# A change to a kernel

A Trainium2 kernel in Tile. Each change is traced through the code before it is run; then its result is given, and at the end why.

## The inputs

From the reference program:

~~~python
D_MODEL = 1024
BATCH = 1
SEQ = 512
DEPTH = 2
N_EVEN = (DEPTH + 1) // 2
N_ODD = DEPTH // 2
NORM_EPS = 1e-6
SSD_HEAD_DIM = 64
SSD_HEADS = 16
SSD_GROUPS = 2
SSD_HEADS_PER_GROUP = SSD_HEADS // SSD_GROUPS
SSD_STATE = 128
SSD_CHUNK = 128
CONV_WIDTH = 4
D_SSM = SSD_HEADS * SSD_HEAD_DIM
CONV_DIM = D_SSM + 2 * SSD_GROUPS * SSD_STATE
GLA_HEADS = 4
GLA_KEY_DIM = D_MODEL // 2
GLA_VAL_DIM = D_MODEL
GLA_HEAD_K = GLA_KEY_DIM // GLA_HEADS
GLA_HEAD_V = GLA_VAL_DIM // GLA_HEADS
GLA_GATE_RANK = 16
GLA_GATE_NORM = 16.0
GLA_CHUNK = 64
IN_SIZES = (D_SSM, CONV_DIM, SSD_HEADS, GLA_KEY_DIM, GLA_KEY_DIM, GLA_VAL_DIM, GLA_VAL_DIM, GLA_GATE_RANK)
IN_COLS = sum(IN_SIZES)
MIX_WIDTH = D_SSM + GLA_VAL_DIM
MLA_HEADS = 16
MLA_NOPE = 64
MLA_ROPE = 32
MLA_V = 64
MLA_Q_RANK = 384
MLA_KV_RANK = 256
ROPE_THETA = 10000.0
ATTN_BLOCK = 128
FFN_HIDDEN = -(-(8 * D_MODEL) // (3 * 256)) * 256
kernel_name = 'hybrid_ssd_gla_mla_trunk'
~~~

The reference program's inputs, by name, type and shape:

~~~text
x: float32 [1, 512, 1024]
mix_norm_even: float32 [1, 1024]
w_in_even: float32 [1, 1024, 5664]
conv_w: float32 [1, 4, 1536]
conv_b: float32 [1, 1536]
dt_bias: float32 [1, 16]
a_log: float32 [1, 16]
d_skip: float32 [1, 16]
ssd_norm: float32 [1, 1024]
gla_gk_w2: float32 [1, 16, 512]
gla_gk_b: float32 [1, 512]
gla_norm: float32 [1, 256]
w_out_even: float32 [1, 2048, 1024]
mix_norm_odd: float32 [1, 1024]
w_dqkv: float32 [1, 1024, 672]
q_lora_norm: float32 [1, 384]
w_uq: float32 [1, 384, 1536]
kv_lora_norm: float32 [1, 256]
w_ukv: float32 [1, 256, 2048]
q_nope_norm: float32 [1, 64]
q_rope_norm: float32 [1, 32]
k_nope_norm: float32 [1, 64]
k_rope_norm: float32 [1, 32]
w_o_mla: float32 [1, 1024, 1024]
ffn_norm: float32 [2, 1024]
w_gate: float32 [2, 1024, 2816]
w_up: float32 [2, 1024, 2816]
w_down: float32 [2, 2816, 1024]
~~~

## The kernel

This version passes the check below. Parts that the changes do not touch are left out, as marked.

~~~python
from contextlib import ExitStack
import concourse.bass as bass
import concourse.tile as tile
from concourse import mybir
from concourse.masks import make_identity
from concourse._compat import with_exitstack
F32 = mybir.dt.float32
F32R = mybir.dt.float32r
I32 = mybir.dt.int32
AF = mybir.ActivationFunctionType
ALU = mybir.AluOpType
AX = mybir.AxisListType
PSUM = bass.MemoryType.PSUM
DRAM = bass.MemoryType.DRAM
P = 128
T = 512
D = 1024
KD = 8
HID = 2816
KH = HID // P
EPS = 1e-6
AHEAD = 200
PV = {}
_n = 0
for _name, _cols in (
    ("n_even", 8), ("n_odd", 8), ("n_ffn", 16), ("ssd_norm", 8), ("gla_norm", 2),
    ("conv_w", 48), ("conv_b", 12), ("d_skip", 8), ("gk_b", 4), ("q_lora", 3),
    ("kv_lora", 2), ("q_gain", 1), ("k_gain", 1),
):
    PV[_name] = _n
    _n += _cols
NPV = _n
@with_exitstack
def kernel_body(ctx: ExitStack, tc: tile.TileContext, A, yT, stop=99):
    nc = tc.nc
    V, S, G, E = nc.vector, nc.scalar, nc.gpsimd, nc.tensor
    const = ctx.enter_context(tc.tile_pool(name="const", bufs=1))
    res = ctx.enter_context(tc.tile_pool(name="res", bufs=1))
    wp = ctx.enter_context(tc.tile_pool(name="wp", bufs=3))
    pacc = ctx.enter_context(tc.tile_pool(name="pacc", bufs=5, space=PSUM))
    paux = ctx.enter_context(tc.tile_pool(name="paux", bufs=3, space=PSUM))
    dpool = ctx.enter_context(tc.tile_pool(name="dpool", bufs=1, space=DRAM))
    cnt = [0]
    def nm(s):
        cnt[0] += 1
        return f"{s}_{cnt[0]}"
    def acc():
        return pacc.tile([P, T], F32, tag="acc", name=nm("acc"))
    def aux():
        return paux.tile([P, T], F32, tag="aux", name=nm("aux"))
    X = []
    for c in range(KD):
        t = res.tile([P, T], F32, tag=f"x{c}", name=f"x{c}")
        nc.sync.dma_start(t, A["xT"][c * P:(c + 1) * P, :])
        X.append(t)
    pv = const.tile([P, NPV], F32, name="pv")
    nc.scalar.dma_start(pv, A["pv"])
    def col(name, i=0, lo=0, hi=P):
        j = PV[name] + i
        return pv[lo:hi, j:j + 1]
    ident = const.tile([P, P], F32, name="ident")
    make_identity(nc, ident)
    ones = const.tile([P, 32], F32, name="ones")
    G.memset(ones, 1.0)
    sel = const.tile([P, 4, P], F32, name="sel")
# ... lines 66 to 68 left out
    tri = const.tile([P, P], F32, name="tri")
# ... lines 70 to 72 left out
    tri_i = const.tile([P, P], I32, name="tri_i")
# ... lines 74 to 76 left out
    def split(raw_ap, th, tl, bufs, pool):
        hi = pool.tile([P, T], F32R, tag=th, name=nm(th), bufs=bufs)
        lo = pool.tile([P, T], F32R, tag=tl, name=nm(tl), bufs=bufs)
        S.copy(hi, raw_ap)
        V.tensor_tensor(lo, raw_ap, hi.bitcast(F32), ALU.subtract)
        return hi, lo
    def weight(src, kc, m):
        with tc.high_priority(offset=AHEAD):
            return weight_now(src, kc, m)
    def weight_now(src, kc, m):
        raw = wp.tile([P, KD * P], F32, tag="wraw", name=nm("wraw"), bufs=2)
        r = raw[:, :kc * m]
        nc.sync.dma_start(r.rearrange("p (k m) -> p k m", k=kc), src)
        hi = wp.tile([P, KD * P], F32R, tag="whi", name=nm("whi"))
        lo = wp.tile([P, KD * P], F32R, tag="wlo", name=nm("wlo"))
        S.copy(hi[:, :kc * m], r)
        V.tensor_tensor(lo[:, :kc * m], r, hi.bitcast(F32)[:, :kc * m], ALU.subtract)
        return (hi[:, :kc * m].rearrange("p (k m) -> p k m", k=kc),
                lo[:, :kc * m].rearrange("p (k m) -> p k m", k=kc))
    def mm3(out, ah, al, bh, bl, first, last):
        E.matmul(out, ah, bh, start=first, stop=False)
        E.matmul(out, ah, bl, start=False, stop=False)
        E.matmul(out, al, bh, start=False, stop=last)
    def dense(ps, w, xs):
        n = len(xs)
        for k, (xh, xl) in enumerate(xs):
            mm3(ps, w[0][:, k, :], w[1][:, k, :], xh, xl, k == 0, k == n - 1)
    def rsqrt(pool, m, shape, tag):
        h = pool.tile(shape, I32, tag=tag + "i", name=nm(tag + "i"), bufs=1)
        y = pool.tile(shape, F32, tag=tag + "y", name=nm(tag + "y"), bufs=1)
        t = pool.tile(shape, F32, tag=tag + "t", name=nm(tag + "t"), bufs=1)
        V.tensor_scalar(h, m.bitcast(I32), 1, None, ALU.logical_shift_right)
        V.tensor_scalar(y.bitcast(I32), h, -1.0, float(0x5F3759DF), ALU.mult, ALU.add)
        for _ in range(3):
            V.tensor_tensor(t, y, y, ALU.mult)
            V.scalar_tensor_tensor(t, m, -0.5, t, ALU.mult, ALU.mult)
            V.scalar_tensor_tensor(y, t, 1.5, y, ALU.add, ALU.mult)
        return y
    def rstd(ssq, n, pool, tag):
        ps = aux()
        for c in range(4):
            E.matmul(ps[32 * c:32 * c + 32, :P], ones, ssq[:, c * P:(c + 1) * P],
                     start=True, stop=True)
        m = const.tile([P, P], F32, tag="rs_m", name=nm("rs_m"))
        V.tensor_scalar(m, ps[:, :P], 1.0 / n, EPS, ALU.mult, ALU.add)
        y = rsqrt(const, m, [P, P], "rs")
        pb = aux()
        for c in range(4):
            E.matmul(pb[:, c * P:(c + 1) * P], sel[:, c, :], y, start=True, stop=True)
        R = pool.tile([P, T], F32, tag=tag, name=nm(tag), bufs=1)
        S.copy(R, pb)
        return R
    class Norm:
        def __init__(self, gain, off, pool=res):
            self.gain, self.off, self.pool = gain, off, pool
            self.parts = []
            self.ssq = None
        def add(self, c):
            x = X[c]
            hi = self.pool.tile([P, T], F32R, tag=f"xh{c}", name=nm("xh"))
            lo = self.pool.tile([P, T], F32R, tag=f"xl{c}", name=nm("xl"))
            g = col(self.gain, self.off + c)
            S.activation(hi, x, AF.Copy, scale=g)
            V.scalar_tensor_tensor(lo, x, g, hi.bitcast(F32), ALU.mult, ALU.subtract)
            self.parts.append((hi, lo))
            sq = res.tile([P, T], F32, tag="sq", name=nm("sq"), bufs=2)
            S.activation(sq, x, AF.Square)
            if self.ssq is None:
                self.ssq = sq
            else:
                s2 = res.tile([P, T], F32, tag="ssq", name=nm("ssq"), bufs=2)
                V.tensor_tensor(s2, self.ssq, sq, ALU.add)
                self.ssq = s2
        def done(self):
            self.R = rstd(self.ssq, D, res, "R")
            return self.R
    def tok_scalar(R):
        ps = aux()
        for c in range(4):
            E.transpose(ps[:, c * P:(c + 1) * P], R[:, c * P:(c + 1) * P], ident)
        r = const.tile([P, 4], F32, tag="rtok", name=nm("rtok"))
        V.tensor_copy(r, ps.rearrange("p (c x) -> p c x", c=4)[:, :, 0])
        return r
    def gate(pool, tag, ps, R, bufs):
        h = pool.tile([P, T], F32, tag="cva", name=nm(tag + "h"), bufs=2)
        V.scalar_tensor_tensor(h, ps, 0.5, R, ALU.mult, ALU.mult)
        t = pool.tile([P, T], F32, tag="cvt", name=nm(tag + "t"), bufs=2)
        S.activation(t, h, AF.Tanh)
        g = pool.tile([P, T], F32, tag=tag, name=nm(tag), bufs=bufs)
        V.scalar_tensor_tensor(g, t, 1.0, h, ALU.add, ALU.mult)
        return g
# ... lines 168 to 170 left out
    R = nrm.done()
    xp = nrm.parts
    def out_round(r, parts, nxt=None):
        for m2 in range(4):
            w = weight(A["w_out"][r, m2], 4, 256)
            for j in range(2):
                m = 2 * m2 + j
                ps = acc()
                dense(ps, (w[0][:, :, j * P:(j + 1) * P], w[1][:, :, j * P:(j + 1) * P]), parts)
                V.tensor_tensor(X[m], X[m], ps, ALU.add)
                if nxt is not None:
                    nxt.add(m)
    ffn_norm = Norm("n_ffn", 0)
    mixp = tc.tile_pool(name="mixp", bufs=8)
    mix = mixp.__enter__()
    def to_parts(src):
        return split(src, "mxh", "mxl", 5, mix)
    with tc.tile_pool(name="gkp", bufs=1) as gkp:
        rtok = tok_scalar(R)
        w = weight(A["w_dtgk"], KD, 48)
        ps = acc()
        dense(ps[:48], w, xp)
        dg = gkp.tile([48, T], F32, name="dg")
        V.tensor_tensor(dg, ps[:48], R[:48], ALU.mult)
        w2 = gkp.tile([48, T], F32, name="w2")
        nc.scalar.dma_start(w2[32:48, :], A["gk_w2"])
        dtb = gkp.tile([P, 16], F32, name="dtb")
        nc.scalar.dma_start(dtb, A["dt_bias"].partition_broadcast(P))
        alog = gkp.tile([P, 16], F32, name="alog")
        nc.scalar.dma_start(alog, A["a_log"].partition_broadcast(P))
        rmask = gkp.tile([P, T], F32, name="rmask")
        G.memset(rmask, 1.0)
        G.memset(rmask.rearrange("p (c j) -> p c j", c=8)[:, :, 0:1], 0.0)
        gcum = gkp.tile([P, 4, T], F32, name="gcum")
        with tc.tile_pool(name="gkt", bufs=1) as gkt:
            ga = gkt.tile([P, 4, T], F32, name="ga")
            gm = gkt.tile([P, 4, T], F32, name="gm")
            for h in range(4):
                ps = aux()
                E.matmul(ps, w2[32:48, h * P:(h + 1) * P], dg[32:48, :], start=True, stop=True)
                S.activation(ga[:, h, :], ps, AF.Abs, bias=col("gk_b", h))
                V.tensor_scalar(gm[:, h, :], ps, col("gk_b", h), 0.0, ALU.add, ALU.min)
            ge = gkt.tile([P, 4, T], F32, name="ge")
            S.activation(ge, ga, AF.Exp, scale=-1.0)
            S.activation(ga, ge, AF.Ln, bias=1.0)
            V.tensor_tensor(gm, gm, ga, ALU.subtract)
            for h in range(4):
                V.tensor_tensor_scan(gcum[:, h, :], rmask, gm[:, h, :], 0.0, ALU.mult, ALU.add)
        ps = aux()
        for c in range(4):
            E.transpose(ps[:, 16 * c:16 * c + 16], dg[0:16, c * P:(c + 1) * P], ident[0:16, 0:16])
        dr = gkp.tile([P, 4, 16], F32, name="dr")
        V.tensor_tensor(dr, ps[:, :64].rearrange("p (c h) -> p c h", c=4),
                        dtb.unsqueeze(1).to_broadcast([P, 4, 16]), ALU.add)
        da = gkp.tile([P, 4, 16], F32, name="da")
        S.activation(da, dr, AF.Abs)
        S.activation(da, da, AF.Exp, scale=-1.0)
        db = gkp.tile([P, 4, 16], F32, name="db")
        V.tensor_scalar(db, da, 2.0, None, ALU.add)
        V.reciprocal(db, db)
        V.tensor_tensor(da, da, db, ALU.mult)
        V.tensor_tensor(db, da, da, ALU.mult)
        dp = gkp.tile([P, 4, 16], F32, name="dp")
        V.tensor_scalar(dp, db, 1.0 / 15, None, ALU.mult)
        for n in (13, 11, 9, 7, 5, 3):
            V.scalar_tensor_tensor(dp, dp, 1.0 / n, db, ALU.add, ALU.mult)
        V.scalar_tensor_tensor(dp, dp, 1.0, da, ALU.add, ALU.mult)
        V.tensor_scalar(dr, dr, 0.0, None, ALU.max)
        dt = gkp.tile([P, 4, 16], F32, name="dt")
        V.scalar_tensor_tensor(dt, dp, 2.0, dr, ALU.mult, ALU.add)
        av = gkp.tile([P, 16], F32, name="av")
        S.activation(av, alog, AF.Exp)
        at = gkp.tile([P, 4, 16], F32, name="at")
        V.scalar_tensor_tensor(at, dt, -1.0, av.unsqueeze(1).to_broadcast([P, 4, 16]),
                               ALU.mult, ALU.mult)
        ps = aux()
        for c in range(4):
            E.matmul(ps[:16, c * P:(c + 1) * P], at[:, c, :], tri, start=True, stop=True)
        acf = gkp.tile([16, T], F32, name="acf")
        V.tensor_copy(acf, ps[:16])
        acd = dpool.tile([16, T], F32, name="acd")
        nc.sync.dma_start(acd, acf)
        ps = aux()
        for c in range(4):
            E.transpose(ps[:, 16 * c:16 * c + 16], acf[:, c * P:(c + 1) * P], ident[0:16, 0:16])
        act = gkp.tile([P, 4, 16], F32, name="act")
        V.tensor_copy(act, ps[:, :64].rearrange("p (c h) -> p c h", c=4))
        with tc.tile_pool(name="ssd", bufs=2) as sp:
            cw = sp.tile([P, 60], F32, name="cw", bufs=1)
            j = PV["conv_w"]
            V.tensor_scalar(cw, pv[:, j:j + 60], 0.5, None, ALU.mult)
            def conv(i, tag, bufs):
                w = weight(A["w_xbc"][i], KD, P)
                ps = acc()
                dense(ps, w, xp)
                xpad = sp.tile([P, T + 3], F32, tag="xpad", name=nm("xpad"))
                G.memset(xpad[:, 0:3], 0.0)
                V.tensor_tensor(xpad[:, 3:], ps, R, ALU.mult)
                a = sp.tile([P, T], F32, tag="cva", name=nm("cva"))
                S.activation(a, xpad[:, 3:], AF.Identity, bias=cw[:, 48 + i:49 + i],
                             scale=cw[:, 36 + i:37 + i])
                for k in range(3):
                    V.scalar_tensor_tensor(a, xpad[:, k:k + T], cw[:, 12 * k + i:12 * k + i + 1], a,
                                           ALU.mult, ALU.add)
                t = sp.tile([P, T], F32, tag="cvt", name=nm("cvt"))
                S.activation(t, a, AF.Tanh)
                o = sp.tile([P, T], F32, tag=tag, name=nm(tag), bufs=bufs)
                V.scalar_tensor_tensor(o, t, 1.0, a, ALU.add, ALU.mult)
                return o
            def group(g):
                bT = conv(8 + g, "bT", 1)
                cT = conv(10 + g, "cT", 2)
                ps = aux()
                for c in range(4):
                    E.matmul(ps[:, c * P:(c + 1) * P], bT[:, c * P:(c + 1) * P],
                             cT[:, c * P:(c + 1) * P], start=True, stop=True)
                cb = sp.tile([P, 4, P], F32, tag="cb", name=nm("cb"))
                V.tensor_tensor(cb, ps.rearrange("p (c l) -> p c l", c=4),
                                tri.unsqueeze(1).to_broadcast([P, 4, P]), ALU.mult)
                ps = aux()
                for c in range(3):
                    E.transpose(ps[:, c * P:(c + 1) * P], bT[:, c * P:(c + 1) * P], ident)
                btok = sp.tile([P, 3, P], F32, tag="btok", name=nm("btok"))
                S.copy(btok, ps[:, :3 * P].rearrange("p (c l) -> p c l", c=3))
                return cb, cT, btok
            def z_gate(f):
                w = weight(A["w_z"][f], KD, P)
                ps = acc()
                dense(ps, w, xp)
                return gate(sp, "z", ps, R, 2)
            def core(f, xs, zg, cb, cT, btok):
                acb = sp.tile([P, 2, T], F32, tag="acb", name=nm("acb"))
                nc.sync.dma_start(acb, acd[2 * f:2 * f + 2, :].partition_broadcast(P))
                last = acb.rearrange("p h (c l) -> p c h l", c=4)[:, :, :, P - 1]
                te = sp.tile([P, 3, 2], F32, tag="te", name=nm("te"))
                V.tensor_tensor(te, last[:, 0:3, :], act[:, 0:3, 2 * f:2 * f + 2], ALU.subtract)
                S.activation(te, te, AF.Exp)
                cd = sp.tile([P, 2, 2], F32, tag="cd", name=nm("cd"))
                S.activation(cd, last[:, 1:3, :], AF.Exp)
                mt = sp.tile([P, 2, 4, P], F32, tag="mt", name=nm("mt"))
                for h in range(2):
                    for c in range(4):
                        V.tensor_scalar(mt[:, h, c, :], acb[:, h, c * P:(c + 1) * P],
                                        act[:, c, 2 * f + h:2 * f + h + 1], 0.0,
                                        ALU.subtract, ALU.min)
                S.activation(mt, mt, AF.Exp)
                for h in range(2):
                    V.tensor_tensor(mt[:, h], mt[:, h], cb, ALU.mult)
                ea = sp.tile([P, 3 * P], F32, tag="ea", name=nm("ea"))
                for h in range(2):
                    S.activation(ea[64 * h:64 * h + 64, :], acb[64 * h:64 * h + 64, h, P:], AF.Exp)
                ps = aux()
                for c in range(4):
                    E.transpose(ps[:, c * P:(c + 1) * P], xs[:, c * P:(c + 1) * P], ident)
                xdt = sp.tile([P, 4, 2, 64], F32, tag="xdt", name=nm("xdt"))
                V.tensor_tensor(xdt, ps.rearrange("p (c h e) -> p c h e", c=4, h=2),
                                dt[:, :, 2 * f:2 * f + 2].unsqueeze(3).to_broadcast([P, 4, 2, 64]),
                                ALU.mult)
                xde = sp.tile([P, 3, 2, 64], F32, tag="xde", name=nm("xde"), bufs=1)
                V.tensor_tensor(xde, xdt[:, 0:3], te.unsqueeze(3).to_broadcast([P, 3, 2, 64]),
                                ALU.mult)
                pst = aux()
                for c in range(3):
                    E.matmul(pst[:, c * P:(c + 1) * P], btok[:, c, :],
                             xde[:, c].rearrange("p h e -> p (h e)"), start=True, stop=True)
                hs = sp.tile([P, 3, P], F32, tag="hs", name=nm("hs"), bufs=1)
                S.copy(hs[:, 0, :], pst[:, 0:P])
                for c in (1, 2):
                    for h in range(2):
                        V.scalar_tensor_tensor(hs[:, c, 64 * h:64 * h + 64],
                                               hs[:, c - 1, 64 * h:64 * h + 64],
                                               cd[:, c - 1, h:h + 1],
                                               pst[:, c * P + 64 * h:c * P + 64 * h + 64],
                                               ALU.mult, ALU.add)
                pd = aux()
                for c in range(4):
                    for h in range(2):
                        E.matmul(pd[64 * h:64 * h + 64, c * P:(c + 1) * P], xdt[:, c, h, :],
                                 mt[:, h, c, :], start=True, stop=True)
                po = aux()
                for c in range(3):
                    E.matmul(po[:, c * P:(c + 1) * P], hs[:, c, :], cT[:, (c + 1) * P:(c + 2) * P],
                             start=True, stop=True)
                y = sp.tile([P, T], F32, tag="y", name=nm("y"), bufs=5)
                V.scalar_tensor_tensor(y, xs, col("d_skip", f), pd, ALU.mult, ALU.add)
                V.tensor_tensor(ea, po[:, :3 * P], ea, ALU.mult)
                V.tensor_tensor(y[:, P:], y[:, P:], ea, ALU.add)
                V.tensor_tensor(y, y, zg, ALU.mult)
                return y
            def group_norm(g, ys, ssq):
                Rg = rstd(ssq, 512, sp, "Rg")
                parts = []
                for j, y in enumerate(ys):
                    V.scalar_tensor_tensor(y, y, col("ssd_norm", 4 * g + j), Rg, ALU.mult, ALU.mult)
                    parts.append(to_parts(y))
                return parts
            rounds = []
            for f in range(8):
                g = f // 4
                if f % 4 == 0:
                    bc = group(g)
                    ys, ssq = [], None
                xs = conv(f, "xs", 3)
                zg = z_gate(f)
                if f == 4:
                    out_round(0, rounds[0])
                y = core(f, xs, zg, *bc)
                ys.append(y)
                sq = res.tile([P, T], F32, tag="sq", name=nm("ysq"), bufs=2)
                S.activation(sq, y, AF.Square)
                if ssq is not None:
                    V.tensor_tensor(sq, ssq, sq, ALU.add)
                ssq = sq
                if f % 4 == 3:
                    rounds.append(group_norm(g, ys, ssq))
        with tc.tile_pool(name="gla", bufs=2) as gp:
            scb = []
            for j in range(2):
                t = gp.tile([P, 4, P], F32, name=f"sc{j}", bufs=1)
                G.memset(t, 0.0)
                scb.append(t)
            def inner(h, after_dense=None):
                gc = gcum[:, h, :]
                gc8 = gc.rearrange("p (c j) -> p c j", c=8)
                el = gp.tile([P, 8], F32, tag="el", name=nm("el"))
                S.activation(el, gc8[:, :, 63], AF.Exp, scale=1.0 / 16)
                el2 = el.rearrange("p (r two) -> p r two", two=2)
                w = weight(A["w_q"][h], KD, P)
                ps = acc()
                dense(ps, w, xp)
                e1 = gp.tile([P, T], F32, tag="e1", name=nm("e1"))
                S.activation(e1, gc, AF.Exp, scale=1.0 / 16)
                qd = gp.tile([P, T], F32, tag="qd", name=nm("qd"))
                V.scalar_tensor_tensor(qd, ps, P ** -0.5, R, ALU.mult, ALU.mult)
                V.tensor_tensor(qd, qd, e1, ALU.mult)
                qp = gp.tile([P, 4, 2, 64], F32, tag="qp", name=nm("qp"))
                qd4 = qd.rearrange("p (r two j) -> p r two j", r=4, two=2)
                S.copy(qp[:, :, 0, :], qd4[:, :, 0, :])
                V.tensor_tensor(qp[:, :, 1, :], qd4[:, :, 1, :],
                                el2[:, :, 0:1].to_broadcast([P, 4, 64]), ALU.mult)
                w = weight(A["w_k"][h], KD, P)
                ps = acc()
                dense(ps, w, xp)
                kr = gp.tile([P, T], F32, tag="kr", name=nm("kr"))
                V.tensor_tensor(kr, ps, R, ALU.mult)
                e2 = gp.tile([P, T], F32, tag="e1", name=nm("e1"))
                S.activation(e2, gc, AF.Exp, scale=-1.0 / 16)
                ki = gp.tile([P, T], F32, tag="ki", name=nm("ki"))
                V.tensor_tensor(ki, kr, e2, ALU.mult)
                e3 = gp.tile([P, T], F32, tag="e1", name=nm("e3"))
                V.tensor_tensor(e3.rearrange("p (c j) -> p c j", c=8),
                                gc8[:, :, 63:64].to_broadcast([P, 8, 64]), gc8, ALU.subtract)
                S.activation(e3, e3, AF.Exp, scale=1.0 / 16)
                ke = kr
                V.tensor_tensor(ke, kr, e3, ALU.mult)
                kp = gp.tile([P, 4, 2, 64], F32, tag="kp", name=nm("kp"))
                ke4 = ke.rearrange("p (r two j) -> p r two j", r=4, two=2)
                V.tensor_tensor(kp[:, :, 0, :], ke4[:, :, 0, :],
                                el2[:, :, 1:2].to_broadcast([P, 4, 64]), ALU.mult)
                S.copy(kp[:, :, 1, :], ke4[:, :, 1, :])
                wv = [weight(A["w_v"][h, j], 4, 256) for j in range(2)]
                v = gp.tile([P, 4, 256], F32, tag="v", name=nm("v"))
                for i in range(4):
                    ps = acc()
                    for k in range(KD):
                        wh, wl = wv[k // 4]
                        xh, xl = xp[k]
                        mm3(ps[:, :256], xh[:, i * P:(i + 1) * P], xl[:, i * P:(i + 1) * P],
                            wh[:, k % 4, :], wl[:, k % 4, :], k == 0, k == KD - 1)
                    S.activation(v[:, i, :], ps[:, :256], AF.Copy, scale=rtok[:, i:i + 1])
                if after_dense is not None:
                    after_dense()
                ps = aux()
                for r in range(4):
                    a, b, d = r * P, r * P + 64, r * P + P
                    E.matmul(ps[0:64, a:b], ki[:, a:b], qd[:, a:b], start=True, stop=True)
                    E.matmul(ps[64:P, b:d], ki[:, b:d], qd[:, b:d], start=True, stop=True)
                    E.matmul(ps[0:64, b:d], ke[:, a:b], qd[:, b:d], start=True, stop=True)
                sc = scb[h % 2]
                ps4 = ps.rearrange("p (r q) -> p r q", r=4)
                V.copy_predicated(sc[0:64], tri_i[0:64].unsqueeze(1).to_broadcast([64, 4, P]), ps4[0:64])
                V.copy_predicated(sc[64:P, :, 64:P],
                                  tri_i[64:P, 64:P].unsqueeze(1).to_broadcast([64, 4, 64]),
                                  ps4[64:P, :, 64:P])
                ps = aux()
                for r in range(3):
                    E.transpose(ps[:, r * P:(r + 1) * P], kp[:, r].rearrange("p two j -> p (two j)"), ident)
                kt = gp.tile([P, 3, P], F32, tag="kt", name=nm("kt"))
                S.copy(kt, ps[:, :3 * P].rearrange("p (r d) -> p r d", r=3))
                ed = gp.tile([P, 4], F32, tag="ed", name=nm("ed"))
                V.tensor_tensor(ed, el2[:, :, 0], el2[:, :, 1], ALU.mult)
                st = gp.tile([P, 3, 256], F32, tag="st", name=nm("st"), bufs=1)
                for r in range(3):
                    ps = aux()
                    E.matmul(ps[:, :256], kt[:, r, :], v[:, r, :], start=True, stop=True)
                    if r == 0:
                        S.copy(st[:, 0, :], ps[:, :256])
                    else:
                        V.scalar_tensor_tensor(st[:, r, :], st[:, r - 1, :], ed[:, r:r + 1], ps[:, :256],
                                               ALU.mult, ALU.add)
                os, ssq = [], None
                for e in range(2):
                    ps = aux()
                    for r in range(4):
                        o = ps[:, r * P:(r + 1) * P]
                        E.matmul(o, v[:, r, e * P:(e + 1) * P], sc[:, r, :], start=True, stop=(r == 0))
                        if r:
                            E.matmul(o, st[:, r - 1, e * P:(e + 1) * P],
                                     qp[:, r].rearrange("p two j -> p (two j)"), start=False, stop=True)
                    o = gp.tile([P, T], F32, tag="o", name=nm("o"), bufs=5)
                    S.copy(o, ps)
                    os.append(o)
                    sq = res.tile([P, T], F32, tag="sq", name=nm("osq"), bufs=2)
                    S.activation(sq, o, AF.Square)
                    if e:
                        V.tensor_tensor(sq, sq, ssq, ALU.add)
                    ssq = sq
                Ro = rstd(ssq, 256, gp, "Ro")
                for e in range(2):
                    V.scalar_tensor_tensor(os[e], os[e], col("gla_norm", e), Ro, ALU.mult, ALU.mult)
                return os
            def outer(h, os):
                parts = []
                for e in range(2):
                    w = weight(A["w_g"][2 * h + e], KD, P)
                    ps = acc()
                    dense(ps, w, xp)
                    gg = gate(gp, "g", ps, R, 1)
                    V.tensor_tensor(os[e], os[e], gg, ALU.mult)
                    parts.append(to_parts(os[e]))
                return parts
# ... lines 502 to 510 left out
            out_round(3, p23, ffn_norm)
    mixp.__exit__(None, None, None)
    def ffn(layer, norm, nxt, held):
        R = norm.done()
        xp = norm.parts
        with tc.tile_pool(name="ffn", bufs=2) as fp:
            hid = []
            for c in range(KH):
                w = weight(A["w_gate"][layer, c], KD, P)
                pg = acc()
                dense(pg, w, xp)
                w = weight(A["w_up"][layer, c], KD, P)
                pu = acc()
                dense(pu, w, xp)
                g = fp.tile([P, T], F32, tag="fg", name=nm("fg"))
                V.tensor_tensor(g, pg, R, ALU.mult)
                S.activation(g, g, AF.Silu)
                u = fp.tile([P, T], F32, tag="fu", name=nm("fu"))
                V.tensor_tensor(u, pu, R, ALU.mult)
                V.tensor_tensor(u, u, g, ALU.mult)
                if c < held:
                    hid.append(split(u, f"xh{c}", f"xl{c}", 1, res))
                else:
                    hid.append(split(u, "fhh", "fhl", KH - held, fp))
            for m in range(KD):
                ps = acc()
                k0 = 0
                for j, n in enumerate((8, 8, 6)):
                    w = weight(A["w_down"][layer, m][:, k0:k0 + n, :], n, P)
                    for k in range(n):
                        mm3(ps, w[0][:, k, :], w[1][:, k, :], *hid[k0 + k], k0 + k == 0, k0 + k == KH - 1)
                    k0 += n
                V.tensor_tensor(X[m], X[m], ps, ALU.add)
                if nxt is not None:
                    nxt.add(m)
                else:
                    nc.sync.dma_start(yT[m * P:(m + 1) * P, :], X[m])
    mla_norm = Norm("n_odd", 0)
    ffn(0, ffn_norm, mla_norm if stop > 1 else None, 0)
    if stop <= 1:
        return
    R = mla_norm.done()
    xp = mla_norm.parts
    with tc.tile_pool(name="mla", bufs=2) as mp, tc.tile_pool(name="mla1", bufs=1) as m1:
        r1 = tok_scalar(R)
        tabs = []
        for who in ("q", "k"):
            gr = m1.tile([P, 32], F32, name="gr" + who)
            nc.scalar.dma_start(gr, A[who + "_rope_norm"].partition_broadcast(P))
            cs = m1.tile([P, 2, 4, 32], F32, name="cs" + who)
# ... lines 561 to 567 left out
        am = m1.tile([P, T], F32, name="am")
        G.memset(am, 0.0)
        G.affine_select(out=am[:, 3 * P:], in_=am[:, 3 * P:], compare_op=ALU.is_ge, fill=-1e30, base=0,
                        pattern=[[-1, P]], channel_multiplier=1)
        w = weight(A["w_kr"], KD, 32)
        ps = acc()
        dense(ps[:32], w, xp)
        krr = m1.tile([32, T], F32, name="krr")
        V.tensor_copy(krr, ps[:32])
        lora, lsq = {}, {}
        for who, n0, n in (("q", 0, 3), ("kv", 3, 2)):
            lora[who], ssq = [], None
            for c in range(n):
                w = weight(A["w_dqkv"][n0 + c], KD, P)
                ps = acc()
                dense(ps, w, xp)
                hi = m1.tile([P, T], F32R, name=nm("lh"))
                lo = m1.tile([P, T], F32R, name=nm("ll"))
                g = col(who + "_lora", c)
                S.activation(hi, ps, AF.Copy, scale=g)
                V.scalar_tensor_tensor(lo, ps, g, hi.bitcast(F32), ALU.mult, ALU.subtract)
                lora[who].append((hi, lo))
                sq = mp.tile([P, T], F32, tag="lsq", name=nm("lsq"))
                S.activation(sq, ps, AF.Square)
                if ssq is not None:
                    V.tensor_tensor(sq, sq, ssq, ALU.add)
                ssq = sq
            lsq[who] = ssq
        ps = aux()
        for j, who in enumerate(("q", "kv")):
            for i in range(4):
                E.matmul(ps[:, 4 * j + i:4 * j + i + 1], lsq[who][:, i * P:(i + 1) * P], ones[:, 0:1],
                         start=True, stop=True)
        lm = m1.tile([P, 2, 4], F32, name="lm")
        V.tensor_scalar(lm[:, 0], ps[:, 0:4], 1.0 / 384, None, ALU.mult)
        V.tensor_scalar(lm[:, 1], ps[:, 4:8], 1.0 / 256, None, ALU.mult)
        r1b = r1.unsqueeze(1).to_broadcast([P, 2, 4])
        V.tensor_tensor(lm, lm, r1b, ALU.mult)
        V.tensor_tensor(lm, lm, r1b, ALU.mult)
        V.tensor_scalar(lm, lm, EPS, None, ALU.add)
        cf = rsqrt(m1, lm, [P, 2, 4], "lr")
        V.tensor_tensor(cf, cf, r1b, ALU.mult)
        def rope(dst, src, tab, shape):
            h = shape[2]
            ra = tab[:, 0].unsqueeze(2).to_broadcast(shape)
            rb = tab[:, 1].unsqueeze(2).to_broadcast(shape)
            t = mp.tile(shape, F32, tag=f"rt{h}", name=nm("rt"), bufs=1)
            V.tensor_tensor(t[:, :, :, 0:16], src[:, :, :, 16:32], rb[:, :, :, 0:16], ALU.mult)
            V.tensor_tensor(t[:, :, :, 16:32], src[:, :, :, 0:16], rb[:, :, :, 16:32], ALU.mult)
            V.tensor_tensor(dst, src, ra, ALU.mult)
            V.tensor_tensor(dst, dst, t, ALU.add)
        ps = aux()
        for i in range(4):
            E.transpose(ps[:, 32 * i:32 * i + 32], krr[:, i * P:(i + 1) * P], ident[0:32, 0:32])
        kt = m1.tile([P, 4, 1, 32], F32, name="krtok")
        V.tensor_tensor(kt[:, :, 0, :], ps[:, :P].rearrange("p (i r) -> p i r", i=4),
                        r1.unsqueeze(2).to_broadcast([P, 4, 32]), ALU.mult)
        ksq = m1.tile([P, 4, 32], F32, name="krsq")
        V.tensor_tensor(ksq, kt[:, :, 0, :], kt[:, :, 0, :], ALU.mult)
        km = m1.tile([P, 4], F32, name="krm")
# ... lines 628 to 631 left out
        kro = m1.tile([P, 4, 1, 32], F32, name="kro")
        rope(kro, kt, tabs[1], [P, 4, 1, 32])
        ps = aux()
        for i in range(4):
            E.transpose(ps[0:32, i * P:(i + 1) * P], kro[:, i, 0, :], ident)
        NK = 6
        kT = []
        for j in range(NK):
            t = m1.tile([96, T], F32, name=f"kT{j}")
# ... lines 641 to 644 left out
            kT.append(t)
        scale = 96 ** -0.5
        oparts = []
        def project(g):
            qs = mp.tile([P, 4, 4, 96], F32, tag="qs", name=nm("qs"))
            wqs = [weight(A["w_uq"][g, j], 3, 192) for j in range(2)]
            for i in range(4):
                ps = acc()
                for j in range(2):
                    for k in range(3):
# ... lines 655 to 660 left out
            ks = mp.tile([P, 4, 4, 64], F32, tag="ks", name=nm("ks"))
            v = mp.tile([P, 4, 4, 64], F32, tag="v", name=nm("v"))
# ... lines 663 to 671 left out
            sq = mp.tile([P, 16, 96], F32, tag="sq", name=nm("sq"), bufs=1)
            st = mp.tile([P, 3, 16], F32, tag="st", name=nm("st"))
# ... lines 674 to 684 left out
            rr = mp.tile([P, 16, 32], F32, tag="rr", name=nm("rr"), bufs=1)
# ... lines 686 to 691 left out
        def attend(g, qs, ks, v):
            for hp in range(2):
# ... lines 694 to 706 left out
                for j in range(2):
# ... lines 708 to 711 left out
                    qT = mp.tile([96, T], F32, tag="qT", name=nm("qT"), bufs=4)
                    S.activation(qT, ps[0:96, :], AF.Copy, scale=col("q_gain", 0, 0, 96))
                    sc = mp.tile([P, 10 * P], F32, tag="sc", name=nm("sc"))
                    mx = mp.tile([P, 4], F32, tag="mx", name=nm("mx"))
                    rs = mp.tile([P, 4], F32, tag="rs", name=nm("rs"))
# ... lines 717 to 735 left out
                    pt = mp.tile([P, 10 * P], F32, tag="pt", name=nm("pt"))
# ... lines 737 to 767 left out
    with tc.tile_pool(name="xw2", bufs=1) as xw2:
# ... lines 769 to 780 left out
    def pieces(w, kc, m):
        return np.ascontiguousarray(w.reshape(kc, P, -1, m).transpose(2, 1, 0, 3))
# ... lines 783 to 803 left out
    def cols(vec):
        return vec.reshape(-1, P).T
# ... lines 806 to 826 left out
def kernel(**inputs):
# ... lines 828 to 834 left out
    for name, a in laid.items():
        arrays[f"in_{name}_dram"] = a
        args[name] = nc.dram_tensor(f"in_{name}_dram", a.shape, mybir.dt.from_np(a.dtype), kind="ExternalInput").ap()
    out = nc.dram_tensor("out_0_dram", (D, T), F32, kind="ExternalOutput").ap()
# ... lines 839 to 844 left out
~~~

## The check

Each version is built for the chip and then run in the instruction-level simulator with its race detector on. The run must end, and the outputs must be finite and agree with the reference within bounds. A version can fail by a data race, a semaphore race, a deadlock, NaN or inf, wrong values, a read of memory that it has not written, or a refusal by the build. The simulator fills memory that was never written with NaN and refuses most reads of bytes that still belong to an earlier tile. Tile gives a tile its slot at its first write; tiles of one tag take their slots in the order in which the code first writes them, while other ready work may be reordered; a deadlock over slots is found when the kernel is built.

## Change 1, to the kernel above

~~~diff
--- before.py
+++ after.py
@@ -20,6 +20,7 @@
 KH = HID // P
 EPS = 1e-6
 AHEAD = 200
+VALUES = (1, 2, 3, 4)
 PV = {}
 _n = 0
 for _name, _cols in (
@@ -144,9 +145,8 @@
             if self.ssq is None:
                 self.ssq = sq
             else:
-                s2 = res.tile([P, T], F32, tag="ssq", name=nm("ssq"), bufs=2)
-                V.tensor_tensor(s2, self.ssq, sq, ALU.add)
-                self.ssq = s2
+                V.tensor_tensor(sq, self.ssq, sq, ALU.add)
+                self.ssq = sq
         def done(self):
             self.R = rstd(self.ssq, D, res, "R")
             return self.R
@@ -186,51 +186,51 @@
     def to_parts(src):
         return split(src, "mxh", "mxl", 5, mix)
     with tc.tile_pool(name="gkp", bufs=1) as gkp:
+        gkt_pool = tc.tile_pool(name="gkt", bufs=1)
+        gkt = gkt_pool.__enter__()
         rtok = tok_scalar(R)
         w = weight(A["w_dtgk"], KD, 48)
         ps = acc()
         dense(ps[:48], w, xp)
-        dg = gkp.tile([48, T], F32, name="dg")
+        dg = gkt.tile([48, T], F32, name="dg")
         V.tensor_tensor(dg, ps[:48], R[:48], ALU.mult)
-        w2 = gkp.tile([48, T], F32, name="w2")
+        w2 = gkt.tile([48, T], F32, name="w2")
         nc.scalar.dma_start(w2[32:48, :], A["gk_w2"])
-        dtb = gkp.tile([P, 16], F32, name="dtb")
+        dtb = gkt.tile([P, 16], F32, name="dtb")
         nc.scalar.dma_start(dtb, A["dt_bias"].partition_broadcast(P))
-        alog = gkp.tile([P, 16], F32, name="alog")
+        alog = gkt.tile([P, 16], F32, name="alog")
         nc.scalar.dma_start(alog, A["a_log"].partition_broadcast(P))
-        rmask = gkp.tile([P, T], F32, name="rmask")
+        rmask = gkt.tile([P, T], F32, name="rmask")
         G.memset(rmask, 1.0)
         G.memset(rmask.rearrange("p (c j) -> p c j", c=8)[:, :, 0:1], 0.0)
         gcum = gkp.tile([P, 4, T], F32, name="gcum")
-        with tc.tile_pool(name="gkt", bufs=1) as gkt:
-            ga = gkt.tile([P, 4, T], F32, name="ga")
-            gm = gkt.tile([P, 4, T], F32, name="gm")
-            for h in range(4):
-                ps = aux()
-                E.matmul(ps, w2[32:48, h * P:(h + 1) * P], dg[32:48, :], start=True, stop=True)
-                S.activation(ga[:, h, :], ps, AF.Abs, bias=col("gk_b", h))
-                V.tensor_scalar(gm[:, h, :], ps, col("gk_b", h), 0.0, ALU.add, ALU.min)
-            ge = gkt.tile([P, 4, T], F32, name="ge")
-            S.activation(ge, ga, AF.Exp, scale=-1.0)
-            S.activation(ga, ge, AF.Ln, bias=1.0)
-            V.tensor_tensor(gm, gm, ga, ALU.subtract)
-            for h in range(4):
-                V.tensor_tensor_scan(gcum[:, h, :], rmask, gm[:, h, :], 0.0, ALU.mult, ALU.add)
+        ga = gkt.tile([P, 4, T], F32, name="ga")
+        gm = gkt.tile([P, 4, T], F32, name="gm")
+        for h in range(4):
+            ps = aux()
+            E.matmul(ps, w2[32:48, h * P:(h + 1) * P], dg[32:48, :], start=True, stop=True)
+            S.activation(ga[:, h, :], ps, AF.Abs, bias=col("gk_b", h))
+            V.tensor_scalar(gm[:, h, :], ps, col("gk_b", h), 0.0, ALU.add, ALU.min)
+        S.activation(ga, ga, AF.Exp, scale=-1.0)
+        S.activation(ga, ga, AF.Ln, bias=1.0)
+        V.tensor_tensor(gm, gm, ga, ALU.subtract)
+        for h in range(4):
+            V.tensor_tensor_scan(gcum[:, h, :], rmask, gm[:, h, :], 0.0, ALU.mult, ALU.add)
         ps = aux()
         for c in range(4):
             E.transpose(ps[:, 16 * c:16 * c + 16], dg[0:16, c * P:(c + 1) * P], ident[0:16, 0:16])
-        dr = gkp.tile([P, 4, 16], F32, name="dr")
+        dr = gkt.tile([P, 4, 16], F32, name="dr")
         V.tensor_tensor(dr, ps[:, :64].rearrange("p (c h) -> p c h", c=4),
                         dtb.unsqueeze(1).to_broadcast([P, 4, 16]), ALU.add)
-        da = gkp.tile([P, 4, 16], F32, name="da")
+        da = gkt.tile([P, 4, 16], F32, name="da")
         S.activation(da, dr, AF.Abs)
         S.activation(da, da, AF.Exp, scale=-1.0)
-        db = gkp.tile([P, 4, 16], F32, name="db")
+        db = gkt.tile([P, 4, 16], F32, name="db")
         V.tensor_scalar(db, da, 2.0, None, ALU.add)
         V.reciprocal(db, db)
         V.tensor_tensor(da, da, db, ALU.mult)
         V.tensor_tensor(db, da, da, ALU.mult)
-        dp = gkp.tile([P, 4, 16], F32, name="dp")
+        dp = gkt.tile([P, 4, 16], F32, name="dp")
         V.tensor_scalar(dp, db, 1.0 / 15, None, ALU.mult)
         for n in (13, 11, 9, 7, 5, 3):
             V.scalar_tensor_tensor(dp, dp, 1.0 / n, db, ALU.add, ALU.mult)
@@ -238,15 +238,15 @@
         V.tensor_scalar(dr, dr, 0.0, None, ALU.max)
         dt = gkp.tile([P, 4, 16], F32, name="dt")
         V.scalar_tensor_tensor(dt, dp, 2.0, dr, ALU.mult, ALU.add)
-        av = gkp.tile([P, 16], F32, name="av")
+        av = gkt.tile([P, 16], F32, name="av")
         S.activation(av, alog, AF.Exp)
-        at = gkp.tile([P, 4, 16], F32, name="at")
+        at = gkt.tile([P, 4, 16], F32, name="at")
         V.scalar_tensor_tensor(at, dt, -1.0, av.unsqueeze(1).to_broadcast([P, 4, 16]),
                                ALU.mult, ALU.mult)
         ps = aux()
         for c in range(4):
             E.matmul(ps[:16, c * P:(c + 1) * P], at[:, c, :], tri, start=True, stop=True)
-        acf = gkp.tile([16, T], F32, name="acf")
+        acf = gkt.tile([16, T], F32, name="acf")
         V.tensor_copy(acf, ps[:16])
         acd = dpool.tile([16, T], F32, name="acd")
         nc.sync.dma_start(acd, acf)
@@ -255,6 +255,7 @@
             E.transpose(ps[:, 16 * c:16 * c + 16], acf[:, c * P:(c + 1) * P], ident[0:16, 0:16])
         act = gkp.tile([P, 4, 16], F32, name="act")
         V.tensor_copy(act, ps[:, :64].rearrange("p (c h) -> p c h", c=4))
+        gkt_pool.__exit__(None, None, None)
         with tc.tile_pool(name="ssd", bufs=2) as sp:
             cw = sp.tile([P, 60], F32, name="cw", bufs=1)
             j = PV["conv_w"]
@@ -284,13 +285,13 @@
                 for c in range(4):
                     E.matmul(ps[:, c * P:(c + 1) * P], bT[:, c * P:(c + 1) * P],
                              cT[:, c * P:(c + 1) * P], start=True, stop=True)
-                cb = sp.tile([P, 4, P], F32, tag="cb", name=nm("cb"))
+                cb = sp.tile([P, 4, P], F32, tag="cb", name=nm("cb"), bufs=1)
                 V.tensor_tensor(cb, ps.rearrange("p (c l) -> p c l", c=4),
                                 tri.unsqueeze(1).to_broadcast([P, 4, P]), ALU.mult)
                 ps = aux()
                 for c in range(3):
                     E.transpose(ps[:, c * P:(c + 1) * P], bT[:, c * P:(c + 1) * P], ident)
-                btok = sp.tile([P, 3, P], F32, tag="btok", name=nm("btok"))
+                btok = sp.tile([P, 3, P], F32, tag="btok", name=nm("btok"), bufs=1)
                 S.copy(btok, ps[:, :3 * P].rearrange("p (c l) -> p c l", c=3))
                 return cb, cT, btok
             def z_gate(f):
@@ -310,10 +311,9 @@
                 mt = sp.tile([P, 2, 4, P], F32, tag="mt", name=nm("mt"))
                 for h in range(2):
                     for c in range(4):
-                        V.tensor_scalar(mt[:, h, c, :], acb[:, h, c * P:(c + 1) * P],
-                                        act[:, c, 2 * f + h:2 * f + h + 1], 0.0,
-                                        ALU.subtract, ALU.min)
-                S.activation(mt, mt, AF.Exp)
+                        S.activation(mt[:, h, c, :], acb[:, h, c * P:(c + 1) * P], AF.Relu, scale=-1.0,
+                                     bias=act[:, c, 2 * f + h:2 * f + h + 1])
+                S.activation(mt, mt, AF.Exp, scale=-1.0)
                 for h in range(2):
                     V.tensor_tensor(mt[:, h], mt[:, h], cb, ALU.mult)
                 ea = sp.tile([P, 3 * P], F32, tag="ea", name=nm("ea"))
@@ -364,6 +364,19 @@
                     V.scalar_tensor_tensor(y, y, col("ssd_norm", 4 * g + j), Rg, ALU.mult, ALU.mult)
                     parts.append(to_parts(y))
                 return parts
+            vt = {}
+            def values(h):
+                wv = [weight(A["w_v"][h, j], 4, 256) for j in range(2)]
+                v = gkp.tile([P, 4, 256], F32, name=f"v{h}")
+                for i in range(4):
+                    ps = acc()
+                    for k in range(KD):
+                        wh, wl = wv[k // 4]
+                        xh, xl = xp[k]
+                        mm3(ps[:, :256], xh[:, i * P:(i + 1) * P], xl[:, i * P:(i + 1) * P],
+                            wh[:, k % 4, :], wl[:, k % 4, :], k == 0, k == KD - 1)
+                    S.activation(v[:, i, :], ps[:, :256], AF.Copy, scale=rtok[:, i:i + 1])
+                vt[h] = v
             rounds = []
             for f in range(8):
                 g = f // 4
@@ -372,8 +385,10 @@
                     ys, ssq = [], None
                 xs = conv(f, "xs", 3)
                 zg = z_gate(f)
-                if f == 4:
+                if f == 5:
                     out_round(0, rounds[0])
+                if f in VALUES:
+                    values(VALUES.index(f))
                 y = core(f, xs, zg, *bc)
                 ys.append(y)
                 sq = res.tile([P, T], F32, tag="sq", name=nm("ysq"), bufs=2)
@@ -390,6 +405,7 @@
                 G.memset(t, 0.0)
                 scb.append(t)
             def inner(h, after_dense=None):
+                v = vt[h]
                 gc = gcum[:, h, :]
                 gc8 = gc.rearrange("p (c j) -> p c j", c=8)
                 el = gp.tile([P, 8], F32, tag="el", name=nm("el"))
@@ -428,16 +444,6 @@
                 V.tensor_tensor(kp[:, :, 0, :], ke4[:, :, 0, :],
                                 el2[:, :, 1:2].to_broadcast([P, 4, 64]), ALU.mult)
                 S.copy(kp[:, :, 1, :], ke4[:, :, 1, :])
-                wv = [weight(A["w_v"][h, j], 4, 256) for j in range(2)]
-                v = gp.tile([P, 4, 256], F32, tag="v", name=nm("v"))
-                for i in range(4):
-                    ps = acc()
-                    for k in range(KD):
-                        wh, wl = wv[k // 4]
-                        xh, xl = xp[k]
-                        mm3(ps[:, :256], xh[:, i * P:(i + 1) * P], xl[:, i * P:(i + 1) * P],
-                            wh[:, k % 4, :], wl[:, k % 4, :], k == 0, k == KD - 1)
-                    S.activation(v[:, i, :], ps[:, :256], AF.Copy, scale=rtok[:, i:i + 1])
                 if after_dense is not None:
                     after_dense()
                 ps = aux()
~~~

### Trace

1. The diff, hunk by hunk.
- `VALUES = (1, 2, 3, 4)`: loop trips on which `values` is called.
- `Norm.add`: the running sum goes into `sq` in place. Tag `ssq` in `res` is gone; tag `sq` keeps `bufs=2`.
- `gkt` opens inside `gkp` at once. `dg`, `w2`, `dtb`, `alog`, `rmask`, `ga`, `gm` live there. `ge` is gone, and Exp and Ln run in place on `ga`. `dr`, `da`, `db`, `dp` move to `gkt`.
- `av`, `at`, `acf` move to `gkt`.
- `gkt_pool.__exit__` after the copy into `act`.
- `cb` and `btok` drop to `bufs=1`.
- `mt` is formed on ScalarE by Relu with `scale=-1.0` and a bias column of `act`, then Exp with `scale=-1.0`.
- New `values(h)`: tiles `v0`..`v3` in `gkp`, tags `wraw`/`whi`/`wlo`, PSUM tag `acc`.
- `out_round(0, ...)` moves from f=4 to f=5; `values` is called for f=1..4.
- `inner` takes `v = vt[h]`; its own V projection is removed.

2. `Norm.add`. Can two `sq` slots carry the chain? Chunk 0 writes sq0 (slot A) and becomes `ssq`. Chunk 1 writes sq1 (slot B), and the add reads sq0 and writes sq1, which frees slot A. Chunk 2 takes A, and its add reads sq1. Chunk 7 takes B and `rstd` reads it. No tile waits on a reader that needs a third slot. Across users of the tag: `ffn_norm.add` runs inside `out_round(3, p23, ffn_norm)`, the last line of the `gla` block, and `ffn` calls `norm.done()` first. For `mla_norm`, `R = mla_norm.done()` follows the down loop. The `sq` in `project` belongs to pool `mp`. The add keeps its operands, so the sum has the same value. The callers at lines 168 to 170 and 769 to 780 are left out.

3. Lifetimes in `gkt`. Which tiles are read after the exit? `core` reads `act`, `dt` and `acd`; `inner` reads `gcum`; `values` reads `rtok`. `act`, `dt` and `gcum` still say `gkp.tile`, `acd` is in `dpool`, and `rtok` comes from `const`. The last reads of moved tiles: `dg` by the transposes of `dg[0:16]`, `acf` by `dma_start(acd, acf)` and the four transposes, `rmask` and `gm` by the scan, `at` by the `tri` matmuls. All precede `__exit__`. The pools nest in order: `gkt` closes before `ssd` opens.

4. In-place `ga`. After Abs, `ga = |ps + b|`. Exp gives exp(-ga), and Ln with `bias=1.0` gives ln(1 + exp(-ga)), the value the `ge` detour produced. Input and output are the same access pattern, as in `S.activation(da, da, AF.Exp, ...)`, and Tile tracks the read-after-write between the two activations on one tile.

5. `cb` and `btok` with one slot. `group(0)` writes them at f=0, and `core(0..3)` reads them. `group(1)` writes at f=4 and needs the release after `core(3)`'s `V.tensor_tensor(mt[:, h], mt[:, h], cb, ...)` and `pst` matmuls. Does `core(3)` need anything that `group(1)` holds? While waiting, `group(1)` holds two `aux` tiles at most, of three. Tiles of tag `aux` are first written in code order, so `core(3)`'s `ps`, `pst`, `pd`, `po` and the two tiles in `rstd` for `Rg` receive slots earlier. The wait points backward and no cycle forms.

6. The new `mt`. The Trainium skill, "ScalarE: Activation LUTs", gives func(scale·in + bias) with a per-partition bias operand allowed. So the first activation yields relu(act − acb), and Exp with scale −1 yields exp(−max(act − acb, 0)) = exp(min(acb − act, 0)), the old value. With acb=−3, act=−1: relu(2)=2, exp(−2); old min(−2,0)=−2. With acb=−1, act=−3: relu(−2)=0, result 1; old min(2,0)=0. The bias `act[:, c, 2f+h : 2f+h+1]` is an fp32 SBUF column of shape [128,1], largest index 15 of 16 at f=7, h=1. The eight activations cover all of `mt` before Exp reads it. ScalarE neighbours are the Exp into `cd` and the Exp on `mt`; Relu is in every table set.

7. `values`. f=1,2,3,4 give h=0,1,2,3, so `vt` is full before `gla` opens. `rtok` is written at the top of `gkp`; the next tile of tag `rtok` is `r1` in the MLA part. `xp` is still the first norm's parts. Each `acc` tile gets 24 matmuls into columns 0..255 with `start` on the first only, one group per bank. The two weights hold two of three `whi`/`wlo` slots, 4·256 = 1024 = `KD*P` columns. Their readers need only `xp` and `acc` slots. At f=4 the order is `group(1)` (two `acc`), `conv`, `z_gate`, then four `acc` tiles for `values(3)`, each freed by its own `S.activation(v[:, i, :], ...)`. All four rows of `v` are written. The names `v0`..`v3` differ, so each has its own slot. With the block in `inner` removed, the reads `v[:, r, :]` now depend on the `values` writes through the tile.

8. Does allocating in `gkp` while `sp` is open break? The passing code allocates `sq` from `res` and `mxh` from `mix` inside the same block, and a pool's slots are sized by tag over the traced code. `gkp` encloses `gla`, so `v0`..`v3` outlive their readers.

9. Moving `out_round(0)` to f=5. `mxh`/`mxl` have 5 slots. `group_norm(0)` at f=3 takes four. The next four are taken at f=7, after `out_round(0)` at f=5 has read and freed the first four. `y` has 5 slots: y0..y3 are freed by `to_parts` at f=3, which waits on nothing later, so y4..y7 find slots. `X[m]` receives the same additions in the same order of rounds. Lines 502 to 510, with the other rounds, are left out.

10. SBUF space per partition. `gkp` before: `dg`, `w2`, `rmask`, `acf` 2 KiB each, `gcum` 8 KiB, small tiles about 2 KiB, 18 KiB in all. After: `gcum` 8, four `v` tiles 16, `dt` and `act` 0.5, so 24.5 KiB, up 6.5. In the SSD phase `cb` saves 2 KiB, `btok` 1.5 and `ssq` in `res` 4, net about −1 KiB. In the GLA phase tag `v` saves 8 KiB and `ssq` 4, net about −5.5. `gkt` was 24 KiB and is now 16 + 8 + about 1.5 = 25.5, with `gkp` up 6.5 and `res` down 4: that phase grows 4 KiB, but `gkt` is far below `sp`, whose `acb` and `mt` (8 KiB each), `y` (10) and `xs` (6) alone pass it. FFN and MLA phases shrink by 4 KiB.

11. Weighing. The arithmetic of the rewritten `mt`, `ga` and `ssq` is unchanged, no moved tile is read after its pool closes, and peak space does not grow. The riskiest new access is the single-slot write of `cb` and `btok` in `group(1)`; it closes on `bc = group(g)` standing after `core(3)` in code order. Next is the bias operand on Relu, of the same form as `bias=col("gk_b", h)` on Abs and allowed for the instruction. The forecast is a pass, with a build-time deadlock over slots as the remaining risk.

Verdict before the run: it passes the check (chance of passing: 82 in 100).

### Result

The version passed the check.

## Why change 1 passed

A near version produced NaN or inf:

~~~text
NonfiniteError: dt.float32@acb_320_1962_set+512:[[1024, 128], [1, 128]]_acted has 735 nonfinite elements, 4.486083984375%
~~~

From that version to this one:

~~~diff
--- before.py
+++ after.py
@@ -255,5 +255,5 @@
             E.transpose(ps[:, 16 * c:16 * c + 16], acf[:, c * P:(c + 1) * P], ident[0:16, 0:16])
         act = gkp.tile([P, 4, 16], F32, name="act")
-        V.tensor_scalar(act, ps[:, :64].rearrange("p (c h) -> p c h", c=4), -1.0, None, ALU.mult)
+        V.tensor_copy(act, ps[:, :64].rearrange("p (c h) -> p c h", c=4))
         gkt_pool.__exit__(None, None, None)
         with tc.tile_pool(name="ssd", bufs=2) as sp:
@@ -305,5 +305,5 @@
                 last = acb.rearrange("p h (c l) -> p c h l", c=4)[:, :, :, P - 1]
                 te = sp.tile([P, 3, 2], F32, tag="te", name=nm("te"))
-                V.tensor_tensor(te, last[:, 0:3, :], act[:, 0:3, 2 * f:2 * f + 2], ALU.add)
+                V.tensor_tensor(te, last[:, 0:3, :], act[:, 0:3, 2 * f:2 * f + 2], ALU.subtract)
                 S.activation(te, te, AF.Exp)
                 cd = sp.tile([P, 2, 2], F32, tag="cd", name=nm("cd"))
@@ -312,8 +312,9 @@
                 for h in range(2):
                     for c in range(4):
-                        S.activation(mt[:, h, c, :], acb[:, h, c * P:(c + 1) * P], AF.Exp,
+                        S.activation(mt[:, h, c, :], acb[:, h, c * P:(c + 1) * P], AF.Relu, scale=-1.0,
                                      bias=act[:, c, 2 * f + h:2 * f + h + 1])
+                S.activation(mt, mt, AF.Exp, scale=-1.0)
                 for h in range(2):
-                    V.scalar_tensor_tensor(mt[:, h], mt[:, h], 1.0, cb, ALU.min, ALU.mult)
+                    V.tensor_tensor(mt[:, h], mt[:, h], cb, ALU.mult)
                 ea = sp.tile([P, 3 * P], F32, tag="ea", name=nm("ea"))
                 for h in range(2):
~~~

The change holds most narrowly in the new decay mask `mt`. `at` is `-dt · exp(alog)`, never positive, and the `tri` matmul sums it along each chunk, so `acb − act` is positive on one side of the diagonal and grows with distance. This version clamps before the exponential. `S.activation(mt[:, h, c, :], acb[...], AF.Relu, scale=-1.0, bias=act[...])` gives max(act − acb, 0), and `S.activation(mt, mt, AF.Exp, scale=-1.0)` only sees arguments ≤ 0. The form func(scale·in + bias) with a per-partition bias is from the Trainium skill, "ScalarE: Activation LUTs". The bound is from the code.

The near version negated `act` and applied `AF.Exp` with that bias straight to `acb`, clamping only afterwards with `ALU.min` against 1.0. The positive differences overflowed fp32. The message names `acb_320_1962_set+512` with pattern `[[1024, 128], [1, 128]]`. Rows are 2·512 elements, so offset 512 is h=1, c=0, a 128×128 slice. The count fits: 735 of 16384 is 4.486 %. The activated output was stopped before the `min` ran, so the rule that an intermediate inf fails comes from the message. Whether the later `min` would have rescued the result on the chip is not run.

The trace in hindsight. Step 6 decided it: Relu then Exp with scale −1 equals exp(min(acb − act, 0)), which keeps the clamp ahead of Exp. It proved the values equal but did not name overflow as the risk, and step 11 ranked single-slot `cb`/`btok` above it. The pass settles the slot deadlock left open in step 11, that the space of step 10 fits, though not its figures, and the allocation in `gkp` of step 8, for the build and simulator. Steps 2 and 9 rested partly on left-out callers. Step 8 leaned on the passing code doing the same.

To carry over. When a change folds a subtract-and-`min` into ScalarE activations ahead of Exp, check that the clamp still comes before Exp on the masked side of the triangle. A clamp after Exp can leave an intermediate inf, and this check stops on it.
